# Inverse square roots of the norms moved to ScalarE Sqrt plus VectorE reciprocal, and the final output stores split

A Trainium2 kernel in raw Bass, reviewed for correctness before it was run.

## The reference

~~~python
import math
import jax, jax.numpy as jnp
from jax import lax
import numpy as np
D_MODEL = 1024
BATCH = 1
SEQ = 128
DEPTH = 4
DEC_BATCH = 1
DEC_SEQ = 128
PAST_LEN = 128
GRID_W = 64
N_MIXERS = 3
N_DN = (DEPTH + 2) // 3
N_SC = (DEPTH + 1) // 3
N_NA = DEPTH // 3
N_DENSE = (DEPTH + 1) // 2
N_MOE = DEPTH // 2
DN_DK = 128
DN_DV = 128
DN_HEADS = D_MODEL // DN_DK
DN_CONV = 3
DN_CHUNK = 64
SC_CONV = 3
NA_HD = 64
NA_HEADS = D_MODEL // NA_HD
WIN_H = 8
WIN_W = 16
NA_QB = WIN_W
NA_KB = 2 * WIN_W
D_FF = 2816
N_EXPERTS = 8
TOP_K = 2
D_FF_EXPERT = 1408
EPS = 1e-6
NEG_INF = -1e30
kernel_name = "hybrid_diffusion_trunk_step"
def rms_norm(x, g):
    x32 = x.astype(jnp.float32)
    y = x32 * lax.rsqrt(jnp.mean(x32 * x32, axis=-1, keepdims=True) + EPS)
    return (y * g.astype(jnp.float32)).astype(x.dtype)
def l2_norm(x):
    x32 = x.astype(jnp.float32)
    return x32 * lax.rsqrt(jnp.sum(x32 * x32, axis=-1, keepdims=True) + EPS)
def modulate(x, g, shift, scale):
    return rms_norm(x, g) * (1 + scale) + shift
def conv_centred(x, w):
    k = w.shape[0]
    t = x.shape[1]
    p = k // 2
    xp = jnp.pad(x, ((0, 0), (p, p), (0, 0)))
    return sum(xp[:, j:j + t] * w[j] for j in range(k))
def chunk_gated_delta(q, k, v, g, beta, s0):
    b, h, t, dk = q.shape
    dv = v.shape[-1]
    c = DN_CHUNK
    n = t // c
    q = q.reshape(b, h, n, c, dk)
    k = k.reshape(b, h, n, c, dk)
    v = v.reshape(b, h, n, c, dv)
    g = jnp.cumsum(g.reshape(b, h, n, c), axis=-1)
    beta = beta.reshape(b, h, n, c)
    incl = jnp.tril(jnp.ones((c, c), dtype=bool))
    strict = jnp.tril(jnp.ones((c, c), dtype=bool), -1)
    diff = g[..., :, None] - g[..., None, :]
    decay = jnp.where(incl, jnp.exp(jnp.where(incl, diff, 0.0)), 0.0)
    kb = k * beta[..., None]
    a = jnp.where(strict, jnp.einsum('bhnid,bhnjd->bhnij', kb, k) * decay, 0.0)
    lower = a + jnp.eye(c, dtype=a.dtype)
    rhs = jnp.concatenate([v * beta[..., None], kb * jnp.exp(g)[..., None]], axis=-1)
    sol = lax.linalg.triangular_solve(lower, rhs, left_side=True, lower=True, unit_diagonal=True)
    u, w = sol[..., :dv], sol[..., dv:]
    qk = jnp.einsum('bhnid,bhnjd->bhnij', q, k) * decay
    def step(s, xs):
        q_c, k_c, u_c, w_c, g_c, qk_c = xs
        v_new = u_c - jnp.einsum('bhck,bhkv->bhcv', w_c, s)
        o_c = (jnp.einsum('bhck,bhkv->bhcv', q_c * jnp.exp(g_c)[..., None], s)
               + jnp.einsum('bhij,bhjv->bhiv', qk_c, v_new))
        g_last = g_c[..., -1:]
        s = (s * jnp.exp(g_last)[..., None]
             + jnp.einsum('bhck,bhcv->bhkv', k_c * jnp.exp(g_last - g_c)[..., None], v_new))
        return s, o_c
    xs = tuple(jnp.moveaxis(z, 2, 0) for z in (q, k, u, w, g, qk))
    s_final, o = lax.scan(step, s0, xs)
    o = jnp.moveaxis(o, 0, 2).reshape(b, h, t, dv)
    return o, s_final
def deltanet_mixer(h, s0, w_in, w_ab, conv_w, a_log, dt_bias, norm_g, w_out):
    b, t, _ = h.shape
    proj = h @ w_in
    qkv = jax.nn.silu(conv_centred(proj[..., :3 * D_MODEL], conv_w))
    z = proj[..., 3 * D_MODEL:]
    q, k, v = jnp.split(qkv, 3, axis=-1)
    def heads(x, d):
        return x.reshape(b, t, DN_HEADS, d).transpose(0, 2, 1, 3).astype(jnp.float32)
    q = l2_norm(heads(q, DN_DK)) * (DN_DK ** -0.5)
    k = l2_norm(heads(k, DN_DK))
    v = heads(v, DN_DV)
    ab = (h @ w_ab).astype(jnp.float32).reshape(b, t, 2, 2, DN_HEADS)
    g = -jnp.exp(a_log.astype(jnp.float32)) * jax.nn.softplus(ab[:, :, :, 0] + dt_bias.astype(jnp.float32))
    beta = jax.nn.sigmoid(ab[:, :, :, 1])
    g = g.transpose(0, 2, 3, 1)
    beta = beta.transpose(0, 2, 3, 1)
    s0 = s0.astype(jnp.float32)
    o_f, s_f = chunk_gated_delta(q, k, v, g[:, 0], beta[:, 0], s0[:, 0])
    def flip(x):
        return jnp.flip(x, axis=2)
    o_b, s_b = chunk_gated_delta(flip(q), flip(k), flip(v), flip(g[:, 1]), flip(beta[:, 1]), s0[:, 1])
    o = (o_f + flip(o_b)).transpose(0, 2, 1, 3)
    o = rms_norm(o, norm_g) * jax.nn.silu(z.reshape(b, t, DN_HEADS, DN_DV).astype(jnp.float32))
    out = o.reshape(b, t, D_MODEL).astype(h.dtype) @ w_out
    return out, jnp.stack([s_f, s_b], axis=1)
def shortconv_mixer(h, w_in, conv_w, w_out):
    bg, cg, u = jnp.split(h @ w_in, 3, axis=-1)
    return (bg * conv_centred(cg * u, conv_w)) @ w_out
def na_project(h, w_qkv, q_norm, k_norm):
    b, t, _ = h.shape
    q, k, v = jnp.split(h @ w_qkv, 3, axis=-1)
    def heads(x):
        return x.reshape(b, t, NA_HEADS, NA_HD).transpose(0, 2, 1, 3)
    return rms_norm(heads(q), q_norm), rms_norm(heads(k), k_norm), heads(v)
def merge_heads(o):
    b, h, t, d = o.shape
    return o.transpose(0, 2, 1, 3).reshape(b, t, h * d)
def na_context(h, w_qkv, q_norm, k_norm, w_out):
    q, k, v = na_project(h, w_qkv, q_norm, k_norm)
    s = jnp.einsum('bhqd,bhkd->bhqk', q, k).astype(jnp.float32) * (NA_HD ** -0.5)
    p = jax.nn.softmax(s, axis=-1).astype(v.dtype)
    o = jnp.einsum('bhqk,bhkd->bhqd', p, v)
    return merge_heads(o).astype(h.dtype) @ w_out, k, v
def na_latent(h, k_ctx, v_ctx, w_qkv, q_norm, k_norm, rpb, w_out):
    b, n, _ = h.shape
    rows = n // GRID_W
    kh = min(WIN_H, rows)
    ncb = GRID_W // NA_QB
    q, k, v = na_project(h, w_qkv, q_norm, k_norm)
    r = jnp.arange(rows)
    key_rows = jnp.clip(r - kh // 2, 0, rows - kh)[:, None] + jnp.arange(kh)
    c0 = jnp.arange(ncb) * NA_QB
    key_cols = jnp.clip(c0 - WIN_W // 2, 0, GRID_W - NA_KB)[:, None] + jnp.arange(NA_KB)
    q_cols = c0[:, None] + jnp.arange(NA_QB)
    col_start = jnp.clip(q_cols - WIN_W // 2, 0, GRID_W - WIN_W)[..., None]
    col_ok = (key_cols[:, None, :] >= col_start) & (key_cols[:, None, :] < col_start + WIN_W)
    mask = jnp.broadcast_to(col_ok[:, :, None, :], (ncb, NA_QB, kh, NA_KB)).reshape(ncb, NA_QB, kh * NA_KB)
    idx = (key_rows[:, None, :, None] * GRID_W + key_cols[None, :, None, :]).reshape(rows, ncb, kh * NA_KB)
    k_blk = jnp.take(k, idx, axis=2)
    v_blk = jnp.take(v, idx, axis=2)
    q_blk = q.reshape(b, NA_HEADS, rows, ncb, NA_QB, NA_HD)
    dr = key_rows - r[:, None] + (WIN_H - 1)
    dc = jnp.clip(key_cols[:, None, :] - q_cols[:, :, None] + (WIN_W - 1), 0, 2 * WIN_W - 2)
    bias = rpb[:, dr[:, None, None, :, None], dc[None, :, :, None, :]]
    bias = bias.reshape(NA_HEADS, rows, ncb, NA_QB, kh * NA_KB).astype(jnp.float32)
    scale = NA_HD ** -0.5
    s_loc = jnp.einsum('bhrcqd,bhrckd->bhrcqk', q_blk, k_blk).astype(jnp.float32) * scale + bias
    s_loc = jnp.where(mask, s_loc, NEG_INF)
    s_ctx = jnp.einsum('bhrcqd,bhld->bhrcql', q_blk, k_ctx).astype(jnp.float32) * scale
    p = jax.nn.softmax(jnp.concatenate([s_loc, s_ctx], axis=-1), axis=-1)
    nloc = kh * NA_KB
    o = (jnp.einsum('bhrcqk,bhrckd->bhrcqd', p[..., :nloc].astype(v.dtype), v_blk)
         + jnp.einsum('bhrcql,bhld->bhrcqd', p[..., nloc:].astype(v_ctx.dtype), v_ctx))
    o = o.reshape(b, NA_HEADS, n, NA_HD)
    return merge_heads(o).astype(h.dtype) @ w_out
def dense_ffn(h, w_gu, w_down):
    g, u = jnp.split(h @ w_gu, 2, axis=-1)
    return (jax.nn.silu(g) * u) @ w_down
def moe_ffn(h, router, w_gu, w_down):
    logits = (h @ router).astype(jnp.float32)
    top_v, top_i = lax.top_k(logits, TOP_K)
    w = jax.nn.softmax(top_v, axis=-1)
    combine = jnp.sum(jax.nn.one_hot(top_i, N_EXPERTS, dtype=jnp.float32) * w[..., None], axis=-2)
    gu = jnp.einsum('btd,edf->btef', h, w_gu)
    g, u = jnp.split(gu, 2, axis=-1)
    act = jax.nn.silu(g) * u * combine[..., None].astype(h.dtype)
    return jnp.einsum('btef,efd->btd', act, w_down)
def setup_inputs(seed: int = 0) -> dict:
    key = jax.random.key(seed)
    ks = iter(jax.random.split(key, 48))
    f32 = jnp.float32
    D = D_MODEL
    def nrm(shape, s):
        return jax.random.normal(next(ks), shape, f32) * s
    def gain(shape):
        return 1.0 + nrm(shape, 0.05)
    x_prompt = nrm((BATCH, SEQ, D), 1.0)
    x_sample = nrm((DEC_BATCH, DEC_SEQ, D), 1.0)
    state_dn = nrm((DEC_BATCH, N_DN, 2, DN_HEADS, DN_DK, DN_DV), 0.1)
    cache_na_k = nrm((DEC_BATCH, N_NA, NA_HEADS, PAST_LEN, NA_HD), 1.0)
    cache_na_v = nrm((DEC_BATCH, N_NA, NA_HEADS, PAST_LEN, NA_HD), 1.0)
    c = nrm((DEC_BATCH, D), 1.0)
    c_ctx = nrm((D,), 1.0)
    ada_w = nrm((DEPTH, D, 6 * D), D ** -0.5)
    ada_b = nrm((DEPTH, 6 * D), 0.02)
    norm_mix = gain((DEPTH, D))
    norm_ffn = gain((DEPTH, D))
    dn_w_in = nrm((N_DN, D, 4 * D), D ** -0.5)
    dn_w_ab = nrm((N_DN, D, 4 * DN_HEADS), D ** -0.5)
    dn_conv = nrm((N_DN, DN_CONV, 3 * D), DN_CONV ** -0.5)
    dn_a_log = jnp.log(jax.random.uniform(next(ks), (N_DN, 2, DN_HEADS), f32, 1.0, 16.0))
    dt = jnp.exp(jax.random.uniform(next(ks), (N_DN, 2, DN_HEADS), f32, math.log(1e-3), math.log(1e-1)))
    dn_dt_bias = dt + jnp.log(-jnp.expm1(-dt))
    dn_norm = gain((N_DN, DN_DV))
    dn_w_out = nrm((N_DN, D, D), D ** -0.5)
    sc_w_in = nrm((N_SC, D, 3 * D), D ** -0.5)
    sc_conv = nrm((N_SC, SC_CONV, D), SC_CONV ** -0.5)
    sc_w_out = nrm((N_SC, D, D), D ** -0.5)
    na_w_qkv = nrm((N_NA, D, 3 * D), D ** -0.5)
    na_q_norm = gain((N_NA, NA_HD))
    na_k_norm = gain((N_NA, NA_HD))
    na_rpb = nrm((N_NA, NA_HEADS, 2 * WIN_H - 1, 2 * WIN_W - 1), 0.1)
    na_w_out = nrm((N_NA, D, D), D ** -0.5)
    ff_w_gu = nrm((N_DENSE, D, 2 * D_FF), D ** -0.5)
    ff_w_down = nrm((N_DENSE, D_FF, D), D_FF ** -0.5)
    moe_router = nrm((N_MOE, D, N_EXPERTS), D ** -0.5)
    moe_w_gu = nrm((N_MOE, N_EXPERTS, D, 2 * D_FF_EXPERT), D ** -0.5)
    moe_w_down = nrm((N_MOE, N_EXPERTS, D_FF_EXPERT, D), D_FF_EXPERT ** -0.5)
    return {
        "x_prompt": x_prompt, "x_sample": x_sample,
        "state_dn": state_dn, "cache_na_k": cache_na_k, "cache_na_v": cache_na_v,
        "c": c, "c_ctx": c_ctx,
        "ada_w": ada_w, "ada_b": ada_b, "norm_mix": norm_mix, "norm_ffn": norm_ffn,
        "dn_w_in": dn_w_in, "dn_w_ab": dn_w_ab, "dn_conv": dn_conv, "dn_a_log": dn_a_log,
        "dn_dt_bias": dn_dt_bias, "dn_norm": dn_norm, "dn_w_out": dn_w_out,
        "sc_w_in": sc_w_in, "sc_conv": sc_conv, "sc_w_out": sc_w_out,
        "na_w_qkv": na_w_qkv, "na_q_norm": na_q_norm, "na_k_norm": na_k_norm,
        "na_rpb": na_rpb, "na_w_out": na_w_out,
        "ff_w_gu": ff_w_gu, "ff_w_down": ff_w_down,
        "moe_router": moe_router, "moe_w_gu": moe_w_gu, "moe_w_down": moe_w_down,
    }
def reference(x_prompt, x_sample, state_dn, cache_na_k, cache_na_v, c, c_ctx,
              ada_w, ada_b, norm_mix, norm_ffn,
              dn_w_in, dn_w_ab, dn_conv, dn_a_log, dn_dt_bias, dn_norm, dn_w_out,
              sc_w_in, sc_conv, sc_w_out,
              na_w_qkv, na_q_norm, na_k_norm, na_rpb, na_w_out,
              ff_w_gu, ff_w_down, moe_router, moe_w_gu, moe_w_down):
    xp = x_prompt
    xs = x_sample
    new_dn, new_k, new_v = [], [], []
    for i in range(DEPTH):
        m_ctx = jnp.split(jax.nn.silu(c_ctx) @ ada_w[i] + ada_b[i], 6, axis=-1)
        m_lat = [z[:, None, :] for z in jnp.split(jax.nn.silu(c) @ ada_w[i] + ada_b[i], 6, axis=-1)]
        hp = modulate(xp, norm_mix[i], m_ctx[0], m_ctx[1])
        hs = modulate(xs, norm_mix[i], m_lat[0], m_lat[1])
        kind = i % N_MIXERS
        j = i // N_MIXERS
        if kind == 0:
            wts = (dn_w_in[j], dn_w_ab[j], dn_conv[j], dn_a_log[j], dn_dt_bias[j], dn_norm[j], dn_w_out[j])
            s_zero = jnp.zeros((xp.shape[0], 2, DN_HEADS, DN_DK, DN_DV), jnp.float32)
            yp, st = deltanet_mixer(hp, s_zero, *wts)
            ys, _ = deltanet_mixer(hs, state_dn[:, j], *wts)
            new_dn.append(st)
        elif kind == 1:
            yp = shortconv_mixer(hp, sc_w_in[j], sc_conv[j], sc_w_out[j])
            ys = shortconv_mixer(hs, sc_w_in[j], sc_conv[j], sc_w_out[j])
        else:
            yp, kc, vc = na_context(hp, na_w_qkv[j], na_q_norm[j], na_k_norm[j], na_w_out[j])
            ys = na_latent(hs, cache_na_k[:, j], cache_na_v[:, j], na_w_qkv[j], na_q_norm[j],
                           na_k_norm[j], na_rpb[j], na_w_out[j])
            new_k.append(kc)
            new_v.append(vc)
        xp = xp + m_ctx[2] * yp
        xs = xs + m_lat[2] * ys
        hp = modulate(xp, norm_ffn[i], m_ctx[3], m_ctx[4])
        hs = modulate(xs, norm_ffn[i], m_lat[3], m_lat[4])
        f = i // 2
        if i % 2 == 0:
            fp = dense_ffn(hp, ff_w_gu[f], ff_w_down[f])
            fs = dense_ffn(hs, ff_w_gu[f], ff_w_down[f])
        else:
            fp = moe_ffn(hp, moe_router[f], moe_w_gu[f], moe_w_down[f])
            fs = moe_ffn(hs, moe_router[f], moe_w_gu[f], moe_w_down[f])
        xp = xp + m_ctx[5] * fp
        xs = xs + m_lat[5] * fs
    return (xp, xs, jnp.stack(new_dn, axis=1), jnp.stack(new_k, axis=1), jnp.stack(new_v, axis=1))
_drawn_inputs = setup_inputs
def setup_inputs(seed=0):
    import zlib
    import numpy as np
    out = dict(_drawn_inputs(seed))
    spreads = {}
    factors = {'na_q_norm': 7.883, 'na_rpb': 8.0}
    for name, (base, spread) in spreads.items():
        noise = np.random.default_rng([zlib.crc32(name.encode()), seed]).standard_normal(out[name].shape)
        drawn = base * np.exp(spread * noise) if base else spread * noise
        out[name] = __import__('jax').numpy.asarray(drawn.astype(out[name].dtype))
    for name, factor in factors.items():
        out[name] = (out[name] * factor).astype(out[name].dtype)
    return out
~~~

## The kernel before

This version passed the check below.

Parts that the change does not touch are left out, as marked.

~~~python
from contextlib import ExitStack
import numpy as np
import concourse.bass as bass
from concourse import mybir
ALU = mybir.AluOpType
ACT = mybir.ActivationFunctionType
AX = mybir.AxisListType
F32 = mybir.dt.float32
P = 128
DM = 1024
KC = DM // P
T = 128
NT = 2 * T
DEPTH = 4
H = 8
NH = 16
HD = 64
DFF, DFE, NE, TOP_K = 2816, 1408, 8, 2
N_PAR = 12 + 8 + 3 + 4 + 2
GRID_W, WIN_H, WIN_W = 64, 8, 16
EPS = 1e-6
NEG = -1e30
SLOTS = 11
SLOT = 3072
SCR = 3
LEV = 6
KIND = ["dn", "sc", "na", "dn"]
C_ID, C_ONE, C_TF, C_TB, C_BLK, C_NAM, C_LEV = 0, 128, 256, 384, 512, 640, 768
C_RK = C_LEV + LEV * 2 * P
NCONST = C_RK + NE * NE
# ... lines 31 to 91 left out
PLAN = Plan()
DN_LAYERS = [l for l in range(DEPTH) if KIND[l] == "dn"]
def trunk(nc, a, outs):
    y_p, y_s, new_dn, new_k, new_v = outs
    with ExitStack() as ctx:
        def sb(name, shape):
            return ctx.enter_context(nc.sbuf_tensor(name, shape, F32))
        def sem(name):
            return ctx.enter_context(nc.semaphore(name))
# ... lines 101 to 107 left out
        csil = sb("csil", [P, 2, KC])
        eps = sb("eps", [P, 1])
        rstd = sb("rstd", [P, NT])
        work = sb("work", [P, 10240])
        wab = sb("wab", [P, KC, 32])
# ... lines 113 to 115 left out
        ps = ctx.enter_context(nc.psum_tensor("ps", [P, 8, 512], F32))
        rpad = nc.dram_tensor("rpb_rows", (NH * 3, GRID_W * 127), F32, kind="Internal").ap()
# ... lines 118 to 145 left out
        W1, W2, W3, W4 = 2048, 4096, 6144, 8192
        xtok = wk(0, 2, DM)
        prow = wk(2048, 9, P)
        gate_s = wk(W1, 3, NT)
        act_s = wk(W1 + 768, 3, NT)
        ada_rows = wk(W2, 2, 384)
        h_tok = wk(0, 2, DM)
        xg = wk(2048, KC, P)
        y_sum = wk(3072, KC, NT)
        y_e = wk(5120, DM)
        G_sel, G_cmb = wk(6144, 2, P), wk(6400, 2, P)
        S_cmb = wk(6656, NT)
# ... lines 158 to 168 left out
        na_bias = wk(W3, NH, P)
        na_vtok = wk(W4, 2, DM)
        rpb_sb = wk(W4, 127)
        slot_in = [sem(f"slot_in{i}") for i in range(SLOTS)]
# ... lines 173 to 176 left out
        state_out = [sem("state_out0"), sem("state_out1")]
        kv_out, y_out = sem("kv_out"), sem("y_out")
        unit_done = sem("unit_done")
        p_pro, p_ss, p_gu, p_ab, p_at = (sem("p_" + n) for n in ("pro", "ss", "gu", "ab", "at"))
# ... lines 181 to 185 left out
        d_chain, d_pro, d_mod, d_x, d_h, d_prod, d_act, d_mix, d_conv, d_l2, d_vt, d_kt, d_ct = (
            sem("d_" + n) for n in ("chain", "pro", "mod", "x", "h", "prod", "act", "mix", "conv", "l2",
                                    "vt", "kt", "ct"))
        d_gate, d_fin = sem("d_gate"), sem("d_fin")
        d_dec, d_qd, d_m, d_u, d_r0, d_y, d_z, d_v = (
            sem("d_" + n) for n in ("dec", "qd", "m", "u", "r0", "y", "z", "v"))
        d_loc, d_max, d_p, d_pt = (sem("d_" + n) for n in ("loc", "max", "p", "pt"))
        a_chain, a_pro, a_sq, a_rs, a_h, a_pj, a_sl, a_silu, a_l2sq, a_l2r, a_gate = (
            sem("a_" + n) for n in ("chain", "pro", "sq", "rs", "h", "pj", "sl", "silu", "l2sq", "l2r", "gate"))
        a_dec, a_qe, a_t, a_o = (sem("a_" + n) for n in ("dec", "qe", "t", "o"))
# ... lines 196 to 203 left out
        IN_UNITS = {"dn": 16, "sc": 12, "na": 12}
# ... lines 205 to 209 left out
        SMALL = {0: 48, 1: 64, 3: 112}
        FFN0 = {0: 0, 2: 22}
        FB = [0, 1, 7]
        ROWS = [64, 64, 64, 64, 73, 24, 2, 73, 16]
# ... lines 214 to 241 left out
        def SQ(l, b): return scratch(l, (7168 if KIND[l] == "na" else 2560) + 512 * b, 512)
        def RS(l, b): return scratch(l, (8192 if KIND[l] == "na" else 3584) + 512 * b, 512)
        def SS(p): return scratch(2, 4096 + 768 * p, 2, 384)
        def PT(p): return scratch(2, 5632 + 768 * p, 2, 384)
# ... lines 246 to 251 left out
        def _(sp):
            sp.dma_start(cst[:], a["consts"]).then_inc(consts_in, 16)
            sp.dma_start(xtok[:, 0, :], a["x_prompt"][0]).then_inc(x_in, 16)
            sp.dma_start(xtok[:, 1, :], a["x_sample"][0]).then_inc(x_in, 16)
            done = [0]
            def slot_free(n):
# ... lines 258 to 260 left out
            def free(kind, m):
                if kind == "moe":
                    sp.wait_ge(moe["p_down"], done[0] * SLOTS + (m - SLOTS + 1))
                elif kind == "unit":
                    sp.wait_ge(unit_done, m + 1)
                elif m == 1:
                    sp.wait_ge(a_mix, KC)
                    sp.wait_ge(kv_out, 32)
                else:
                    sp.wait_ge(d_mix, 4 if m == 0 else 12)
                    for out in state_out:
                        sp.wait_ge(out, 64 if m == 0 else 128)
            def panel(n, w, n0, width):
                slot_free(n)
                dst = ring[:, PLAN.slot[n], 0:KC * width].rearrange("p (k n) -> p k n", k=KC)
                sp.dma_start(dst, w[:, n0:n0 + width].rearrange("(k p) n -> p k n", p=P)) \
                    .then_inc(slot_in[PLAN.slot[n]], 16)
            def ffn_unit(s, landed, gate, up, down):
                g = ring[:, s, 0:KC * P].rearrange("p (k n) -> p k n", k=KC)
                v = ring[:, s, KC * P:2 * KC * P].rearrange("p (k n) -> p k n", k=KC)
                sp.dma_start(g, gate).then_inc(landed, 16)
                sp.dma_start(v, up).then_inc(landed, 16)
                sp.dma_start(ring[:, s, 2 * KC * P:SLOT], down).then_inc(landed, 16)
            for l in range(DEPTH):
                f = PLAN.first[l]
# ... lines 286 to 299 left out
                    ffn_unit(PLAN.slot[n0 + j], slot_in[PLAN.slot[n0 + j]],
                             gu[:, bass.ds(c, P)].rearrange("(k p) n -> p k n", p=P),
                             gu[:, bass.ds(c + DFF, P)].rearrange("(k p) n -> p k n", p=P),
                             dn[bass.ds(c, P), :])
                def expert(it, j):
                    gu, dn = a["moe_w_gu"][l // 2], a["moe_w_down"][l // 2]
                    e, x = bass.ds(it, 1), PLAN.moe_slot[l][j]
                    ffn_unit(x, moe_in[x],
                             gu[e, :, j * P:(j + 1) * P].rearrange("e (k p) n -> p (e k) n", p=P),
                             gu[e, :, DFE + j * P:DFE + (j + 1) * P].rearrange("e (k p) n -> p (e k) n", p=P),
                             dn[e, j * P:(j + 1) * P, :].rearrange("e p n -> (e p) n"))
                if l % 2 == 0:
                    for j in range(SLOTS):
                        slot_free(n0 + j)
                        dense(0, j)
                    with sp.Fori(1, DFF // DFE) as it:
                        for j in range(SLOTS):
                            sp.wait_ge(unit_done, it * SLOTS + (n0 + j - SLOTS + 1))
                            dense(it, j)
                else:
                    for j in range(SLOTS):
                        if PLAN.moe_before[l][j]:
                            free(*PLAN.moe_before[l][j])
                        expert(0, j)
                    sp.wait_ge(moe["d_np"], l // 2 + 1)
                    n_more = sp.value_load(rounds[0:1, 0:1], min_val=NE - 1, max_val=2 * NE - 1)
                    with sp.Fori(0, n_more) as r:
                        for j in range(SLOTS):
                            sp.wait_ge(moe["p_down"], (done[0] + r) * SLOTS + (j + 1))
                            expert((r + 1) % NE, j)
                    done[0] = sp.snap(done[0] + n_more + 1)
            sp.wait_ge(d_fin, 4)
            sp.dma_start(y_p[0], xtok[:, 0, :]).then_inc(y_out, 16)
            sp.dma_start(y_s[0], xtok[:, 1, :]).then_inc(y_out, 16)
            sp.wait_ge(y_out, 32)
        @block.gpsimd
        def _(po):
            def rows(k, r0, src):
                po.dma_start(prow[r0:r0 + src.shape[0], k, 0:src.shape[1]], src).then_inc(par_in, 16)
            for l in range(DEPTH):
                rows(l, 0, a["ada_b"][l].rearrange("(n p) -> n p", p=P))
                rows(l, 48, a["norm_mix"][l].rearrange("(n p) -> n p", p=P))
                rows(l, 56, a["norm_ffn"][l].rearrange("(n p) -> n p", p=P))
            for l in DN_LAYERS:
                for j in range(3):
                    rows(4 + l, 24 * j, a["dn_conv"][l // 3, j].rearrange("(n p) -> n p", p=P))
                rows(4 + l, 72, a["dn_norm"][l // 3:l // 3 + 1])
            for j in range(3):
                rows(5, 8 * j, a["sc_conv"][0, j].rearrange("(n p) -> n p", p=P))
            for half in range(2):
                for r, nm in enumerate(("na_q_norm", "na_k_norm")):
                    po.dma_start(prow[r:r + 1, 6, half * HD:(half + 1) * HD], a[nm]).then_inc(par_in, 16)
            rows(8, 0, a["c_ctx"].rearrange("(n p) -> n p", p=P))
            rows(8, 8, a["c"][0].rearrange("(n p) -> n p", p=P))
            def dn_small(j):
                po.dma_start(wab[:], a["dn_w_ab"][j].rearrange("(k p) n -> p k n", p=P)).then_inc(small_in, 16)
                po.dma_start(arow[0:1, 0:16], a["dn_a_log"][j:j + 1].rearrange("o d h -> o (d h)")) \
                    .then_inc(small_in, 16)
                po.dma_start(arow[0:1, 16:32], a["dn_dt_bias"][j:j + 1].rearrange("o d h -> o (d h)")) \
                    .then_inc(small_in, 16)
            def dn_states(l):
                i, j = DN_LAYERS.index(l), l // 3
                if isinstance(PLAN.scratch_before[l], int):
                    po.wait_ge(unit_done, PLAN.scratch_before[l] + 1)
# ... lines 364 to 384 left out
            for r in range(2):
                for r2 in range(2):
                    src = bass.AP(rpad.tensor, (r2 - r + 1) * GRID_W * 127 + 63,
                                  [[126, GRID_W], [3 * GRID_W * 127, NH], [1, GRID_W]])
                    po.dma_start(na_bias[r * GRID_W:(r + 1) * GRID_W, :, r2 * GRID_W:(r2 + 1) * GRID_W],
                                 src).then_inc(bias_in, 16)
            po.dma_start(kctok.rearrange("p (h d) -> p h d", h=NH),
                         a["cache_na_k"][0, 0].rearrange("h l d -> l h d")).then_inc(ctx_in, 16)
# ... lines 393 to 406 left out
        def _(pe):
# ... lines 408 to 413 left out
            for b in range(4):
                for k in range(2):
                    for g in range(2):
                        c = 2 * b + k
                        ins = pe.transpose(ps[:, 2 + b, (2 * k + g) * P:(2 * k + g + 1) * P],
                                           xtok[:, g, c * P:(c + 1) * P], ident)
                ins.then_inc(p_pro, 1)
            pe.wait_ge(par_in, 16 * N_PAR)
# ... lines 422 to 473 left out
            def sums(l, w, src_bank, mat):
                pe.wait_ge(a_l2sq, L20[l] + w + 1)
                if w >= 2:
                    pe.wait_ge(a_l2r, L20[l] + w - 1)
                mm(ps[:, src_bank, :], mat, SQ(l, w % 2)).then_inc(p_l2, 1)
            def deltanet(l):
# ... lines 480 to 566 left out
                def s_z(h, p, hd, X, Y, Z):
                    pe.wait_ge(d_y, hd + 1)
                    for c, d, g in combos():
                        src, dst = (slice(0, 64), slice(64, 128)) if d == 0 else (slice(64, 128), slice(0, 64))
                        ins = mm(ps[dst, Y, c * P:(c + 1) * P], AT(l, p)[src, c, dst], MM(l, p)[src, c, :])
                    ins.then_inc(p_z, 1)
                def s_tz(h, p, hd, X, Y, Z):
# ... lines 574 to 824 left out
                    gate_up(0, j, True)
                    down(0, j - 1, start=j == 1)
                with pe.Fori(1, revs) as it:
                    gate_up(it, 0, False)
                    down(it - 1, SLOTS - 1)
                    for j in range(1, SLOTS):
                        gate_up(it, j, False)
                        down(it, j - 1)
                down(revs - 1, SLOTS - 1, stop=True)
            for l in range(DEPTH):
                ada(l)
                norm(2 * l)
                {"dn": deltanet, "sc": shortconv, "na": attention}[KIND[l]](l)
                out_proj(l)
                norm(2 * l + 1)
                (experts if l % 2 else ffn)(l)
            pe.wait_ge(d_x, 8 * DEPTH)
            for m in range(4):
                for c in range(4):
                    g, ch = m // 2, 4 * (m % 2) + c
                    ins = pe.transpose(ps[:, [0, 1, 6, 7][m], c * P:(c + 1) * P], xT[:, ch, g * P:(g + 1) * P], ident)
                ins.then_inc(p_fin, 1)
        @block.scalar
        def _(act):
            chained = [0]
            def link(ins):
                chained[0] += 1
                ins.then_inc(a_chain, 1)
                act.wait_ge(a_chain, chained[0])
            def f(out, in_, fn, **kw):
                return act.activation(out, in_, fn, **kw)
            def inv_sqrt(out, src, scale):
                link(f(out, src, ACT.Ln, scale=scale, bias=eps[:, 0:1]))
                return f(out, out, ACT.Exp, scale=-0.5)
            act.wait_ge(d_pro, 6)
            f(csil[:].rearrange("p g k -> p (g k)"), par[:, 8, 0:16], ACT.Silu).then_inc(a_pro, 1)
            def norm(s):
                for half in range(2):
                    if s > 0:
                        act.wait_ge(d_x, 4 * s - 2 + 2 * half)
                    else:
                        act.wait_ge(d_pro, 6)
                    f(hT[:, 4 * half:4 * half + 4, :], xT[:, 4 * half:4 * half + 4, :], ACT.Square).then_inc(a_sq, 1)
                act.wait_ge(p_ss, s + 1)
                link(f(rstd[:], ps[:, 7, 0:NT], ACT.Ln, scale=1.0 / DM, bias=eps[:, 0:1]))
                f(rstd[:], rstd[:], ACT.Exp, scale=-0.5).then_inc(a_rs, 1)
                l, m = s // 2, s % 2
                for k in range(KC):
                    act.wait_ge(d_h, 8 * s + k + 1)
                    f(hT[:, k, P:NT], mixT[:, k, P:NT], ACT.Identity, scale=gsc[:, m, k, 1:2],
                      bias=mod[:, 24 * m + k, 1:2]).then_inc(a_h, 1)
            def group(l, w, src, scale):
                f(SQ(l, w % 2), src, ACT.Square).then_inc(a_l2sq, 1)
            def group_rs(l, w, bank, scale):
                act.wait_ge(p_l2, L20[l] + w + 1)
                if w >= 2:
                    act.wait_ge(d_l2, L20[l] + w - 1)
                inv_sqrt(RS(l, w % 2), ps[:, bank, :], scale).then_inc(a_l2r, 1)
            def groups(l, srcs, w0, scale, ready):
                n = len(srcs)
                for w in range(n + 1):
                    if w < n:
                        ready(w)
                        if w >= 2:
                            act.wait_ge(p_l2, L20[l] + w0 + w - 1)
                        group(l, w0 + w, srcs[w], scale)
                    if w >= 1:
                        group_rs(l, w0 + w - 1, 2 + (w0 + w - 1) % 2, scale)
            def deltanet(l):
                i = DN_LAYERS.index(l)
                u = PLAN.first[l]["in"]
                dest = [pair(t, w) for t in (qT, kT, mixT) for w in range(4)]
                act.wait_ge(d_conv, 13 * i + 1)
                for w in range(17):
                    if w < 16:
                        act.wait_ge(unit_done, u + w + 1)
                        if w < 12:
                            if w >= 2:
                                act.wait_ge(d_conv, 13 * i + w)
                            f(CB(l, w % 2).rearrange("p c g n -> p (c g) n")[:, :, 1:129], ps4(w % 2),
                              ACT.Copy).then_inc(a_pj, 1)
                        else:
                            f(pair(zT, w - 12), ps[:, w % 2, :], ACT.Silu).then_inc(a_pj, 1)
                    if 1 <= w <= 12:
                        act.wait_ge(d_conv, 13 * i + w + 1)
                        f(dest[w - 1], CY(l, (w - 1) % 2).rearrange("p c n -> p (c n)"), ACT.Silu) \
                            .then_inc(a_sl, 1)
                groups(l, [pair(qT, w) for w in range(4)] + [pair(kT, w) for w in range(4)], 0, 1.0,
                       lambda w: act.wait_ge(a_sl, SL0[l] + 12) if w == 0 else None)
                act.wait_ge(d_gate, 3 * i + 1)
                f(sv(EXPA, 16), sv(DTB, 32)[:, 0:16], ACT.Exp)
                f(sv(EB, 32), sv(BCP, 32), ACT.Exp, scale=-1.0)
                link(f(sv(AU, 32), sv(U_, 32), ACT.Abs))
                link(f(sv(EX, 32), sv(AU, 32), ACT.Exp, scale=-1.0))
                f(sv(LN1, 32), sv(EX, 32), ACT.Ln, bias=ones[:, 0:1]).then_inc(a_gate, 1)
                act.wait_ge(d_gate, 3 * i + 3)
                f(sv(EG, 32), sv(GC, 32), ACT.Exp)
                f(sv(KD, 32), sv(TG, 32), ACT.Exp).then_inc(a_gate, 1)
                def flat(t):
                    return t.rearrange("p c n -> p (c n)")
                def s_qe(h, p, hd, X, Y):
                    act.wait_ge(p_kk, hd + 1)
                    f(QE(l, p), ps4(X)[:, 1:4:2, :], ACT.Exp).then_inc(a_qe, 1)
                def s_dec(h, p, hd, X, Y):
                    act.wait_ge(d_dec, hd + 1)
                    f(flat(TT(l, p)), flat(TT(l, p)), ACT.Exp).then_inc(a_dec, 1)
                def s_t(lev):
                    def g(h, p, hd, X, Y):
# ... lines 933 to 957 left out
            def attention(l):
# ... lines 959 to 973 left out
                def expo(j):
                    p = j % 2
                    act.wait_ge(d_max, j + 1)
                    for hh in range(2):
                        for m, (x, y) in enumerate(((0, 2 * P), (2 * P, 3 * P))):
                            ins = f(SS(p)[:, hh, x:y], SS(p)[:, hh, x:y], ACT.Exp,
                                    bias=sv(MX4, 32)[:, 8 * p + 2 * m + hh:8 * p + 2 * m + hh + 1],
                                    accum_out=sv(MX4, 32)[:, 8 * p + 4 + 2 * m + hh:8 * p + 5 + 2 * m + hh])
                    ins.then_inc(a_exp, 1)
# ... lines 983 to 995 left out
            def experts(l):
                i, q0 = l // 2, done[0]
                act.wait_ge(moe["d_lg"], i + 1)
                f(sv(CMB, 16), sv(CMB, 16), ACT.Exp).then_inc(moe["a_lg"], 1)
                for m in range(0, 4, 2):
                    act.wait_ge(moe["p_ht"], 4 * i + m + 1)
# ... lines 1002 to 1059 left out
        def _(dve):
# ... lines 1061 to 1065 left out
            tt, ts, stt, cp = dve.tensor_tensor, dve.tensor_scalar, dve.scalar_tensor_tensor, dve.tensor_copy
            dve.memset(eps[:], EPS)
            for b in range(4):
                dve.wait_ge(p_pro, b + 1)
# ... lines 1070 to 1073 left out
                ins = cp(par[:, k, 0:r], ps[:, [0, 1, 6][k // 4], (k % 4) * P:(k % 4) * P + r])
            link(ins)
            link(dve.memset(ps[:, 0:2, 0:384], 0.0))
            ts(sv(GQ, 2)[:, 0:1], ones[:, 0:1], float(HD) ** -0.5, None, ALU.mult).then_inc(d_pro, 2)
            def modulation(l):
                dve.wait_ge(d_x, 8 * l)
                for i in range(17):
                    if i < 16:
                        dve.wait_ge(unit_done, PLAN.first[l]["ada"] + i + 1)
                        if i >= 2:
                            dve.wait_ge(p_at, 16 * l + i - 1)
                        cp(ada_rows[:, i % 2, :], ps[:, i % 2, 0:384]).then_inc(d_ae, 1)
                    if i >= 1:
                        t = i - 1
                        dve.wait_ge(p_at, 16 * l + t + 1)
                        part = ps[:, 6 + t % 2, 0:384].rearrange("p (c j m) -> p c m j", c=3, j=4)
                        dve.tensor_reduce(mod[:, 3 * t:3 * t + 3, :], part[:, :, 0:2, :], AX.X, ALU.add) \
                            .then_inc(d_ar, 1)
                dve.wait_ge(d_ar, 16 * (l + 1))
                if l == 0:
                    dve.wait_ge(d_pro, 6)
                link(tt(mod[:], mod[:],
                        par[:, l, 0:48, None].to_broadcast([P, 48, 2]), ALU.add))
                for m in range(2):
                    ins = stt(gsc[:, m], mod[:, 24 * m + 8:24 * m + 16, :], 1.0,
                              par[:, l, 48 + 8 * m:56 + 8 * m, None].to_broadcast([P, KC, 2]), ALU.add, ALU.mult)
                ins.then_inc(d_mod, 1)
                dve.wait_ge(d_mod, l + 1)
            def norm(s):
                m = s % 2
                dve.wait_ge(a_rs, s + 1)
                for k in range(KC):
                    link(tt(mixT[:, k, :], xT[:, k, :], rstd[:], ALU.mult))
                    ts(hT[:, k, 0:P], mixT[:, k, 0:P], gsc[:, m, k, 0:1], mod[:, 24 * m + k, 0:1],
                       ALU.mult, ALU.add).then_inc(d_h, 1)
            def residual(b, bank, col):
                for c in range(2):
                    for g in range(2):
                        k = 2 * b + c
                        ins = stt(xT[:, k, g * P:(g + 1) * P], ps[:, bank, c * NT + g * P:c * NT + (g + 1) * P],
                                  mod[:, col + k, g:g + 1], xT[:, k, g * P:(g + 1) * P], ALU.mult, ALU.add)
                ins.then_inc(d_x, 1)
            def out_proj(l):
                for i in range(4):
                    dve.wait_ge(unit_done, PLAN.first[l]["out"] + i + 1)
                    residual(i, i % 2, 16)
            def conv(ys, xs, ws):
                def v(t):
                    return t.rearrange("p (g n) -> p g n", g=2)
                for tap, first in ((1, True), (0, False), (2, False)):
                    for c in range(2):
                        x = xs[c][:, :, tap:tap + 128]
                        if first:
                            ins = ts(v(ys[c]), x, ws[c](tap), None, ALU.mult)
                        else:
                            ins = stt(v(ys[c]), x, ws[c](tap), v(ys[c]), ALU.mult, ALU.add)
                    if tap != 2:
                        link(ins)
                return ins
            def deltanet(l):
                i = DN_LAYERS.index(l)
                if isinstance(PLAN.scratch_before[l], int):
                    dve.wait_ge(unit_done, PLAN.scratch_before[l] + 1)
                for b in range(2):
                    dve.memset(CB(l, b)[:, :, :, 0:1], 0.0)
                    ins = dve.memset(CB(l, b)[:, :, :, 129:130], 0.0)
                ins.then_inc(d_conv, 1)
                for w in range(12):
                    dve.wait_ge(a_pj, PJ0[l] + w + 1)
                    if w >= 2:
                        dve.wait_ge(a_sl, SL0[l] + w - 1)
                    b = w % 2
                    conv([CY(l, b)[:, c, :] for c in range(2)], [CB(l, b)[:, c] for c in range(2)],
                          [lambda tap, n=2 * w + c: par[:, 4 + l, 24 * tap + n:24 * tap + n + 1]
                           for c in range(2)]).then_inc(d_conv, 1)
                dve.wait_ge(p_ab, 2 * i + 1)
                ab = ps[:, 6, 0:64].rearrange("p (g d k h) -> p d g k h", g=2, d=2, k=2)
                link(cp(sv(DTB, 32), ps[:, 6, 64:96]))
                dtb = sv(DTB, 32)[:, 16:32].rearrange("p (d h) -> p d h", d=2)
                link(tt(sv(U_, 2, 2, H), ab[:, :, :, 0, :], dtb[:, :, None, :].to_broadcast([P, 2, 2, H]), ALU.add))
                cp(sv(BCP, 2, 2, H), ab[:, :, :, 1, :])
                ts(sv(MAX0, 32), sv(U_, 32), 0.0, None, ALU.max).then_inc(d_gate, 1)
                dve.wait_ge(rpb_rows, 16)
                for m in range(4):
                    dve.wait_ge(p_vt, VT0[l] + m + 1)
                    cp(vtok[:, 2 * m:2 * m + 2].rearrange("p h g n -> p (h g n)"), ps[:, 4 + m % 2, :]).then_inc(d_vt, 1)
                for w in range(8):
                    t = pair(qT if w < 4 else kT, w % 4)
                    dve.wait_ge(a_l2r, L20[l] + w + 1)
                    stt(t, t, float(P) ** -0.5 if w < 4 else 1.0, RS(l, w % 2), ALU.mult, ALU.mult).then_inc(d_l2, 1)
                dve.wait_ge(a_gate, 2 * i + 1)
                link(tt(sv(B1, 32), sv(MAX0, 32), sv(LN1, 32), ALU.add))
                expa = sv(EXPA, 16).rearrange("p (d h) -> p d h", d=2)
                for g in range(2):
                    stt(sv(G_, 2, 2, H)[:, :, g, :], sv(B1, 2, 2, H)[:, :, g, :], -1.0, expa, ALU.mult, ALU.mult)
                link(ts(sv(EB, 32), sv(EB, 32), 1.0, None, ALU.add))
                dve.reciprocal(sv(BETA, 32), sv(EB, 32)).then_inc(d_gate, 1)
                for m in range(2):
                    dve.wait_ge(p_kt, KT0[l] + m + 1)
                    cp(ktok[:, 4 * m:4 * m + 4].rearrange("p h n -> p (h n)"), ps[:, 4 + m, :]).then_inc(d_kt, 1)
                dve.wait_ge(p_ab, 2 * i + 2)
                link(cp(sv(GC, 32), ps[:, 7, 0:32]))
                tt(sv(TG, 32), ps[:, 7, 32:64], sv(GC, 32), ALU.subtract).then_inc(d_gate, 1)
                dve.wait_ge(a_gate, 2 * i + 2)
                ts(sv(NEG_EG, 32), sv(EG, 32), -1.0, None, ALU.mult)
                link(tt(sv(BKD, 32), sv(BETA, 32), sv(KD, 32), ALU.mult))
                def col(k, d, g, h):
                    n = (2 * d + g) * H + h
                    return sv(k, 32)[:, n:n + 1]
                def halves(t, m, out, op):
                    for d in range(2):
                        ins = tt(out[:, 2 * d:2 * d + 2, :], t[:, 2 * d:2 * d + 2, :],
                                 m[d][:, None, :].to_broadcast([P, 2, P]), op)
                    return ins
                def s_dec(h, p, hd, X, Y, Z):
                    dve.wait_ge(p_kk, hd + 1)
                    dve.wait_ge(a_qe, hd + 1)
                    for d in range(2):
                        for g in range(2):
                            c = 2 * d + g
                            ins = ts(TT(l, p)[:, c, :], ps[:, X, c * P:(c + 1) * P], col(GC, d, g, h), 0.0,
# ... lines 1195 to 1221 left out
                        tt(UU(l, p), UU(l, p), ps4(Y), ALU.subtract).then_inc(d_u, 1)
                    return f
                def s_y(h, p, hd, X, Y, Z):
                    dve.wait_ge(p_y, hd + 1)
                    cp(MM(l, p), ps4(X)).then_inc(d_y, 1)
                def s_z(h, p, hd, X, Y, Z):
                    dve.wait_ge(p_z, hd + 1)
                    cp(TT(l, p)[64:128, 0:2, :], ps4(Y)[64:128, 0:2, :])
                    cp(TT(l, p)[0:64, 2:4, :], ps4(Y)[0:64, 2:4, :]).then_inc(d_z, 1)
                def s_v(h, p, hd, X, Y, Z):
                    dve.wait_ge(p_tz, hd + 1)
                    m = MM(l, p)
                    tt(m[64:128, 0:2, :], m[64:128, 0:2, :], ps4(X)[64:128, 0:2, :], ALU.subtract)
                    link(tt(m[0:64, 2:4, :], m[0:64, 2:4, :], ps4(X)[0:64, 2:4, :], ALU.subtract))
                    for d in range(2):
                        ts(VS(l, p)[:, d, :], m[:, 2 * d, :], col(BKD, d, 0, h), None, ALU.mult)
                    for d in range(2):
                        for g in range(2):
                            c = 2 * d + g
                            ins = ts(m[:, c, :], m[:, c, :], col(BETA, d, g, h), None, ALU.mult)
                    ins.then_inc(d_v, 1)
                steps = [s_dec, s_qd]
                for lev in range(1, LEV):
                    steps += [s_m(lev), s_u(lev)]
                steps += [s_y, s_z, s_v]
                for h0 in range(0, H, 2):
                    for step in steps:
                        for p in range(2):
                            step(h0 + p, p, H * i + h0 + p, 2 + 2 * p, 3 + 2 * p, 6 + p)
                for m in range(4):
                    dve.wait_ge(a_l2r, L20[l] + 8 + m + 1)
                    t = pair(mixT, m)
                    ins = stt(t, t, par[:, 4 + l, 72:73], RS(l, m % 2), ALU.mult, ALU.mult)
                    ins.then_inc(d_l2, 1)
                    dve.wait_ge(d_l2, L20[l] + 8 + m + 1)
                    tt(t, t, pair(zT, m), ALU.mult).then_inc(d_mix, 1)
            def shortconv(l):
                u = PLAN.first[l]["in"]
                for b in range(2):
                    dve.memset(sc_cu[:, b, :, :, 0:1], 0.0)
                    ins = dve.memset(sc_cu[:, b, :, :, 129:130], 0.0)
                link(ins)
                for j in range(4):
                    b = j % 2
                    dve.wait_ge(a_pj, PJ0[l] + 2 * j + 2)
                    dve.wait_ge(unit_done, u + 3 * j + 3)
                    tt(sc_cu[:, b].rearrange("p c g n -> p (c g) n")[:, :, 1:129],
                       sc_c[:, b].rearrange("p c (g n) -> p (c g) n", g=2), ps4((3 * j + 2) % 2),
                       ALU.mult).then_inc(d_prod, 1)
                    dve.wait_ge(d_prod, j + 1)
                    link(conv([sc_y[:, b, c, :] for c in range(2)], [sc_cu[:, b, c] for c in range(2)],
                               [lambda tap, n=2 * j + c: par[:, 5, 8 * tap + n:8 * tap + n + 1]
                                for c in range(2)]))
                    tt(mixT[:, 2 * j:2 * j + 2, :], sc_y[:, b], sc_b[:, b], ALU.mult).then_inc(d_mix, 1)
            def attention(l):
                dve.wait_ge(bias_in, 64)
                link(tt(na_bias, na_bias, cst[:, None, C_NAM:C_NAM + P].to_broadcast([P, NH, P]), ALU.add))
                for m in range(2):
                    dve.wait_ge(p_ct, m + 1)
                    cp(kctxT[:, 4 * m:4 * m + 4, :].rearrange("p c n -> p (c n)"), ps[:, 6 + m, :]).then_inc(d_ct, 1)
                for m in range(4):
                    dve.wait_ge(p_vt, VT0[l] + m + 1)
                    cp(na_vtok[:, m // 2, 512 * (m % 2):512 * (m % 2) + 512], ps[:, 4 + m % 2, :]).then_inc(d_vt, 1)
                link(ts(sv(GQ, 2)[:, 1:2], par[:, 6, 0:1], sv(GQ, 2)[:, 0:1], None, ALU.mult))
                for w in range(8):
                    t = pair(qT if w < 4 else kT, w % 4)
                    dve.wait_ge(a_l2r, L20[l] + w + 1)
                    stt(t, t, sv(GQ, 2)[:, 1:2] if w < 4 else par[:, 6, 1:2], RS(l, w % 2),
                        ALU.mult, ALU.mult).then_inc(d_l2, 1)
                for m in range(2):
                    dve.wait_ge(p_kt, KT0[l] + m + 1)
                    cp(ktok_na[:, 512 * m:512 * m + 512], ps[:, 4 + m, :]).then_inc(d_kt, 1)
                def local(j):
                    p = j % 2
                    dve.wait_ge(p_s, j + 1)
                    dve.wait_ge(a_cp, j + 1)
                    for hh in range(2):
                        ins = tt(SS(p)[:, hh, 0:P], ps[:, 2 * p + hh, 0:P], na_bias[:, 2 * j + hh, :], ALU.add)
                    ins.then_inc(d_loc, 1)
                    dve.wait_ge(d_loc, j + 1)
                    mx = sv(MX4, 32)[:, 8 * p:8 * p + 4]
                    dve.tensor_reduce(mx[:, 0:2], SS(p)[:, :, 0:2 * P], AX.X, ALU.max)
                    link(dve.tensor_reduce(mx[:, 2:4], SS(p)[:, :, 2 * P:3 * P], AX.X, ALU.max))
                    ts(mx, mx, -1.0, None, ALU.mult).then_inc(d_max, 1)
                def weigh(j):
                    p = j % 2
                    dve.wait_ge(a_exp, j + 1)
                    su = sv(MX4, 32)[:, 8 * p + 4:8 * p + 8]
                    link(dve.reciprocal(su, su))
                    for hh in range(2):
                        for m, (x, y) in enumerate(((0, 2 * P), (2 * P, 3 * P))):
                            ins = ts(SS(p)[:, hh, x:y], SS(p)[:, hh, x:y], su[:, 2 * m + hh:2 * m + hh + 1], None,
                                     ALU.mult)
                    ins.then_inc(d_p, 1)
                local(0)
                for j in range(KC):
                    if j + 1 < KC:
                        local(j + 1)
                    weigh(j)
# ... lines 1321 to 1323 left out
            def routing(l):
# ... lines 1325 to 1346 left out
                link(dve.tensor_reduce(mx[:, 2:4], e, AX.X, ALU.add))
                link(dve.reciprocal(mx[:, 2:4], mx[:, 2:4]))
                link(dve.memset(combv, 0.0))
                link(dve.memset(slotv, -1.0))
# ... lines 1351 to 1456 left out
            for m in range(4):
                dve.wait_ge(p_fin, m + 1)
                cp(xtok[:, m // 2, 512 * (m % 2):512 * (m % 2) + 512], ps[:, [0, 1, 6, 7][m], :]).then_inc(d_fin, 1)
_INS = ["x_prompt", "x_sample", "state_dn", "cache_na_k", "cache_na_v", "c", "c_ctx", "ada_w", "ada_b",
        "norm_mix", "norm_ffn", "dn_w_in", "dn_w_ab", "dn_conv", "dn_a_log", "dn_dt_bias", "dn_norm",
        "dn_w_out", "sc_w_in", "sc_conv", "sc_w_out", "na_w_qkv", "na_q_norm", "na_k_norm", "na_rpb",
        "na_w_out", "ff_w_gu", "ff_w_down", "moe_router", "moe_w_gu", "moe_w_down"]
_OUTS = [(1, T, DM), (1, T, DM), (1, 2, 2, H, P, P), (1, 1, NH, T, HD), (1, 1, NH, T, HD)]
def kernel(**inputs):
# ... lines 1466 to 1469 left out
    for name in _INS + ["consts"]:
        x = shape_constants() if name == "consts" else np.ascontiguousarray(inputs[name])
        arrays[f"in_{name}"] = x
        args[name] = nc.dram_tensor(f"in_{name}", x.shape, mybir.dt.from_np(x.dtype), kind="ExternalInput").ap()
    outs = [nc.dram_tensor(f"out_{i}", shape, F32, kind="ExternalOutput").ap() for i, shape in enumerate(_OUTS)]
# ... lines 1475 to 1478 left out
~~~

## The change

Every norm used to form its inverse square root on ScalarE as `Ln` followed by `Exp` with scale -0.5, with a same-engine wait between the two. Now ScalarE does one `Sqrt` out of PSUM with the same scale and eps bias, and VectorE inverts the result in place just before using it. This covers the eight trunk norms, the DeltaNet q/k and output norms, and the attention q/k norms. At the end, the prompt output is stored as soon as its two copies are done instead of after all four.

~~~diff
--- before.py
+++ after.py
@@ -327,10 +327,11 @@
                         for j in range(SLOTS):
                             sp.wait_ge(moe["p_down"], (done[0] + r) * SLOTS + (j + 1))
                             expert((r + 1) % NE, j)
                     done[0] = sp.snap(done[0] + n_more + 1)
+            sp.wait_ge(d_fin, 2)
+            sp.dma_start(y_p[0], xtok[:, 0, :]).then_inc(y_out, 16)
             sp.wait_ge(d_fin, 4)
-            sp.dma_start(y_p[0], xtok[:, 0, :]).then_inc(y_out, 16)
             sp.dma_start(y_s[0], xtok[:, 1, :]).then_inc(y_out, 16)
             sp.wait_ge(y_out, 32)
         @block.gpsimd
         def _(po):
@@ -852,11 +853,8 @@
                 ins.then_inc(a_chain, 1)
                 act.wait_ge(a_chain, chained[0])
             def f(out, in_, fn, **kw):
                 return act.activation(out, in_, fn, **kw)
-            def inv_sqrt(out, src, scale):
-                link(f(out, src, ACT.Ln, scale=scale, bias=eps[:, 0:1]))
-                return f(out, out, ACT.Exp, scale=-0.5)
             act.wait_ge(d_pro, 6)
             f(csil[:].rearrange("p g k -> p (g k)"), par[:, 8, 0:16], ACT.Silu).then_inc(a_pro, 1)
             def norm(s):
                 for half in range(2):
@@ -865,10 +863,9 @@
                     else:
                         act.wait_ge(d_pro, 6)
                     f(hT[:, 4 * half:4 * half + 4, :], xT[:, 4 * half:4 * half + 4, :], ACT.Square).then_inc(a_sq, 1)
                 act.wait_ge(p_ss, s + 1)
-                link(f(rstd[:], ps[:, 7, 0:NT], ACT.Ln, scale=1.0 / DM, bias=eps[:, 0:1]))
-                f(rstd[:], rstd[:], ACT.Exp, scale=-0.5).then_inc(a_rs, 1)
+                f(rstd[:], ps[:, 7, 0:NT], ACT.Sqrt, scale=1.0 / DM, bias=eps[:, 0:1]).then_inc(a_rs, 1)
                 l, m = s // 2, s % 2
                 for k in range(KC):
                     act.wait_ge(d_h, 8 * s + k + 1)
                     f(hT[:, k, P:NT], mixT[:, k, P:NT], ACT.Identity, scale=gsc[:, m, k, 1:2],
@@ -878,9 +875,9 @@
             def group_rs(l, w, bank, scale):
                 act.wait_ge(p_l2, L20[l] + w + 1)
                 if w >= 2:
                     act.wait_ge(d_l2, L20[l] + w - 1)
-                inv_sqrt(RS(l, w % 2), ps[:, bank, :], scale).then_inc(a_l2r, 1)
+                f(RS(l, w % 2), ps[:, bank, :], ACT.Sqrt, scale=scale, bias=eps[:, 0:1]).then_inc(a_l2r, 1)
             def groups(l, srcs, w0, scale, ready):
                 n = len(srcs)
                 for w in range(n + 1):
                     if w < n:
@@ -1101,8 +1098,9 @@
                 dve.wait_ge(d_mod, l + 1)
             def norm(s):
                 m = s % 2
                 dve.wait_ge(a_rs, s + 1)
+                link(dve.reciprocal(rstd[:], rstd[:]))
                 for k in range(KC):
                     link(tt(mixT[:, k, :], xT[:, k, :], rstd[:], ALU.mult))
                     ts(hT[:, k, 0:P], mixT[:, k, 0:P], gsc[:, m, k, 0:1], mod[:, 24 * m + k, 0:1],
                        ALU.mult, ALU.add).then_inc(d_h, 1)
@@ -1159,8 +1157,9 @@
                     cp(vtok[:, 2 * m:2 * m + 2].rearrange("p h g n -> p (h g n)"), ps[:, 4 + m % 2, :]).then_inc(d_vt, 1)
                 for w in range(8):
                     t = pair(qT if w < 4 else kT, w % 4)
                     dve.wait_ge(a_l2r, L20[l] + w + 1)
+                    link(dve.reciprocal(RS(l, w % 2), RS(l, w % 2)))
                     stt(t, t, float(P) ** -0.5 if w < 4 else 1.0, RS(l, w % 2), ALU.mult, ALU.mult).then_inc(d_l2, 1)
                 dve.wait_ge(a_gate, 2 * i + 1)
                 link(tt(sv(B1, 32), sv(MAX0, 32), sv(LN1, 32), ALU.add))
                 expa = sv(EXPA, 16).rearrange("p (d h) -> p d h", d=2)
@@ -1249,8 +1248,9 @@
                         for p in range(2):
                             step(h0 + p, p, H * i + h0 + p, 2 + 2 * p, 3 + 2 * p, 6 + p)
                 for m in range(4):
                     dve.wait_ge(a_l2r, L20[l] + 8 + m + 1)
+                    link(dve.reciprocal(RS(l, m % 2), RS(l, m % 2)))
                     t = pair(mixT, m)
                     ins = stt(t, t, par[:, 4 + l, 72:73], RS(l, m % 2), ALU.mult, ALU.mult)
                     ins.then_inc(d_l2, 1)
                     dve.wait_ge(d_l2, L20[l] + 8 + m + 1)
@@ -1285,8 +1285,9 @@
                 link(ts(sv(GQ, 2)[:, 1:2], par[:, 6, 0:1], sv(GQ, 2)[:, 0:1], None, ALU.mult))
                 for w in range(8):
                     t = pair(qT if w < 4 else kT, w % 4)
                     dve.wait_ge(a_l2r, L20[l] + w + 1)
+                    link(dve.reciprocal(RS(l, w % 2), RS(l, w % 2)))
                     stt(t, t, sv(GQ, 2)[:, 1:2] if w < 4 else par[:, 6, 1:2], RS(l, w % 2),
                         ALU.mult, ALU.mult).then_inc(d_l2, 1)
                 for m in range(2):
                     dve.wait_ge(p_kt, KT0[l] + m + 1)
~~~

## The check

The check is the build for the chip, then a run in the instruction-level simulator with its race detector on. The run must end, and the outputs must be finite and agree with the reference within bounds. The ways it can end:

A. it passes
B. a data race: two accesses to the same memory (SBUF, PSUM or DRAM) that nothing orders, a PSUM bank conflict among them
C. a semaphore race: a wait that different increments can meet, or an increment or clear that is not ordered with a wait and can change what the wait sees
D. deadlock or hang: instructions wait on each other for ever, whether the build finds the cycle, the simulator stops, or the run times out
E. NaN or inf turns up in an output or on the way
F. wrong values: finite, but they differ from the reference by more than the check allows
G. a read of memory that was never written or still holds another tile's data, or an access out of bounds
H. the build refuses the kernel: no space, an operand or instruction that the hardware rules do not allow, or a check of the builder such as low-precision accumulation
I. the chip stops the program with an error

## The review, before the run

**RS buffers: highest risk, because VectorE now writes what it only read.**
- ScalarE writes `RS(l, w % 2)` and raises `a_l2r`. VectorE waits `a_l2r >= L20[l] + w + 1`, inverts in place under `link`, then `stt` reads it and raises `d_l2`.
- Without `link`, the `stt` could read stale data. The Trainium skill, "VectorE: DVE Perf Modes", says the drain does not make a same-engine read-after-write safe. All three new RS reciprocals are linked.
- Reuse: `group_rs` waits `d_l2 >= L20[l] + w - 1` for w >= 2. For w = 8 (first output group, RS 0) that is 7 completions, so w = 6 is finished. For w = 9 it is 8, so w = 7 is finished. The reciprocal precedes the `stt` that raises `d_l2`, so it is covered too.
- Later users of the same scratch already had to be ordered after the `stt` read. The linked reciprocal is earlier still. The `d_mix` waits in `free` also come after it.

**Every consumer converted?** `a_l2r` announces 12 groups per DeltaNet layer and 8 for attention. The visible consumers are the 8-trip q/k loop, the 4-trip output loop and the attention 8-trip loop. Each inverts exactly once per production. `rstd` has one visible reader, `norm` on VectorE, also inverted once per s.

**rstd.** `a_rs` is raised once per norm, as before. VectorE waits `a_rs >= s + 1`, inverts and links, then multiplies. The next ScalarE write of `rstd` follows `act.wait_ge(d_h, 8 * s + k + 1)` up to k = 7, after all linked `tt` reads. ScalarE's `Identity` does not read `rstd`.

**PSUM banks.** Only `Sqrt` reads bank 7 or banks 2/3 here. Its completion raises `a_rs` or `a_l2r`, the signal raised by the old `Exp`. `sums` still waits `a_l2r >= L20[l] + w - 1` before rewriting the bank used by w - 2.

**Fences lost with the removed ScalarE links.** The old link also stalled ScalarE until its earlier work finished, so hidden reliance on it is the least trusted point.
- SQ reuse has its own `p_l2` wait, or the previous `group_rs` wait for the first two output groups.
- `Square` into `hT` and the later `Identity` into `hT` are ordered through PE by `p_ss`.
- q/k sources written by `Silu` are guarded by `a_sl >= SL0[l] + 12`.
- The `AU`, `EX`, `LN1` chain keeps its own links.
- Group 0 always ran before any `group_rs` link, so its source wait must be explicit already. The attention and output-group `ready` functions are not shown.

**Counters.** `chained[0]` on ScalarE shrinks with the instructions, and `a_chain` is compared against it. The `d_chain` count grows by 8 + 24 + 8 = 40 outside the hardware loops, through `link` itself.

**Final stores.** Copies m = 0, 1 fill `xtok[:, 0, :]`; m = 2, 3 fill `xtok[:, 1, :]`. All `d_fin` increments come from VectorE in order, so `d_fin >= 2` means the prompt half is complete. The early DMA reads columns 0–1023 while VectorE writes 1024–2047, so they are disjoint. `y_out >= 32` needs both DMAs in full.

**Deadlock.** The only new cross-engine wait value is `d_fin >= 2`, below the 4 already reached.

**Numerics.** `1/sqrt(scale*x + eps)` equals the old expression. Sums of squares are non-negative, so the root is at least 1e-3 and the reciprocal at most 1000. The full PSUM regions read are those read before. The Trainium skill, "ScalarE: Activation LUTs", recommends Sqrt with a VectorE reciprocal in place of `Rsqrt`. Its loose sqrt budget concerns the chip's tables; its measured error on [1,2) is 58 ULP.

**Build.** In-place `dve.reciprocal` and a PSUM-source activation with pointer bias are both already used. `inv_sqrt` is gone; its one visible caller, `group_rs`, is rewritten, and every norm in the reference is accounted for.

Chances: A 92%, B 3%, C 1%, D 0.5%, E 0.5%, F 1.5%, G 0.5%, H 1%, I 0%.

Forecast: A

## The result

The version passed the check.

## Which parts matter

Each of these was run through the same check:

- the change without its part at lines 331 to 332 (from `sp.wait_ge(d_fin, 4)`) of the kernel before: passed the check
- the change without its part at lines 856 to 858 (from `def inv_sqrt(out, src, scale):`) of the kernel before: passed the check

## Why

The version passed the check, so the race detector stopped on nothing in that run and the outputs agreed with the reference within the bounds.

**RS buffers.** VectorE now rewrites a buffer it used to only read. ScalarE's `Sqrt` raises `a_l2r` and VectorE waits `dve.wait_ge(a_l2r, L20[l] + w + 1)`. Then `link(dve.reciprocal(RS(l, w % 2), RS(l, w % 2)))` finishes before `stt` reads the buffer.

Within a layer, `group_rs` writes that half again only after `act.wait_ge(d_l2, L20[l] + w - 1)`. At w = 8 this asks for seven completions, so group 6, the last group before it to use RS 0, is done. `d_l2` comes from the `stt`, which follows the linked reciprocal, so the older wait covers the new write too.

A reciprocal without `link` would leave a read after write on one engine with nothing ordering it. The Trainium skill, "VectorE: DVE Perf Modes", says the pipeline drain does not make that safe (not run).

**One inversion per root.** DeltaNet makes 12 groups per layer, consumed by loops of 8 and 4 trips. Attention makes 8, consumed by one loop of 8. Each trip holds one reciprocal. `rstd` is inverted once, before the `for k in range(KC)` loop. A forgotten reciprocal would multiply by the root instead of dividing by it. One placed inside the k loop would flip `rstd` on each trip. Both would give wrong values (not run).

**rstd reuse.** ScalarE waits `d_h` up to `8 * s + 8` before its next norm, and each multiply that reads `rstd` is linked before the `ts` that raises `d_h`.

**PSUM.** The old `Ln` read the bank and the later `Exp` raised the signal. Now the `Sqrt` that reads the bank raises it, so `pe.wait_ge(a_l2r, L20[l] + w - 1)` still means the bank has been read.

**Lost fences.** Removing `Ln` and `Exp` took 8 + 24 + 8 = 40 self-waits from ScalarE. The visible hand-offs have waits of their own: `p_l2` for the squares, `p_ss` for `hT`, `a_sl` for q and k.

**Numerics.** `Sqrt` keeps the same `scale` and `eps` bias as the `Ln` had. The root is at least 1e-3, so the reciprocal is at most 1000 and stays finite.

**Final stores.** VectorE makes the four copies in order, two per half of `xtok`, so `sp.wait_ge(d_fin, 2)` means the prompt half is complete. The remaining copies write other columns. A wait for 1 would have let the store read a half still being filled (not run). The run without lines 331 to 332, which keeps the single wait for 4, also passed, so the early store is not needed for the pass.

**Helper.** The run that kept `inv_sqrt` passed as well. The full version passing without it shows that no call was left in the code that was built.

What the evidence does not settle: no run removed a `link`, a reciprocal or the `Sqrt`, so their necessity rests on reading the code. No measured error or time is shown.

## On a chip

The Trainium skill, "ScalarE: Activation LUTs", gives sqrt a table budget of 65536 ULP, with 58 ULP measured on [1,2), and puts exp and sqrt in different table sets at about 2.7 µs a switch. Accuracy over these inputs and the cost of any extra switches on a chip are therefore left open; no chip run is shown.

## The review in hindsight

The forecast of a pass was right. The deciding step was "Each inverts exactly once per production", which matched 12 and 8 produced groups to the consumer loops. With it went the reuse count: "For w = 8 (first output group, RS 0) that is 7 completions, so w = 6 is finished." Together they closed the case of a missed or repeated inversion and the overwrite of a buffer in use, as far as the code is visible.

The review also asked what the removed self-waits on ScalarE might have ordered by accident, and named for each visible hand-off the wait that remains. That was a sound place to put the least trust, and it said openly which `ready` functions it could not see.

One step was weaker than the others. "every norm in the reference is accounted for" argues from the reference that no call of `inv_sqrt` remained, and no line of code is quoted for it. The full version passing without the helper now supports it.

## What to carry to other kernels

When a computation is split so that another engine finishes it in place, match the number of values produced to the number of finishing instructions, and check that the old release signal comes after the new write. Put a wait on a read after write on one VectorE queue: the skill page on VectorE says the drain does not make it safe. When an instruction with a self-wait is removed, list what else that wait ordered and find the wait that still covers each item. Before letting a store start early, check that the counter it waits on is raised in order, that the value waited for covers every write to the stored bytes, and that the writes still to come touch other bytes.
